# A change to a kernel

A Trainium2 kernel in Tile. Each change is traced through the code before it is run; then its result is given, and at the end why.

## The inputs

From the reference program:

~~~python
D_MODEL = 1024
BATCH = 1
SEQ = 256
DEPTH = 2
DEC_BATCH = 8
DEC_SEQ = 1
PAST_LEN = 256
PAGE_SIZE = 128
HEAD_DIM = D_MODEL // 16
HEADS_PER_GROUP = 4
ATTN_GROUPS = ((128, 1), (512, 4), (2048, 16))
N_GROUPS = len(ATTN_GROUPS)
N_HEADS = N_GROUPS * HEADS_PER_GROUP
ATTN_WIDTH = N_HEADS * HEAD_DIM
POOL_WINDOWS = (2, 4, 8, 16)
POOL_WIDTH = D_MODEL // 4
POOL_GROUP_DIM = POOL_WIDTH // len(POOL_WINDOWS)
POOL_STATE = max(POOL_WINDOWS) - 1
D_FF = ((8 * D_MODEL // 3 + 127) // 128) * 128
N_MOD = 9
IN_WIDTH = 3 * ATTN_WIDTH + POOL_WIDTH + 2 * D_MODEL
EPS = 1e-6
kernel_name = "hybrid_dilated_pool_decoder_step"
_drawn_inputs = setup_inputs
def setup_inputs(seed: int = 0) -> dict:
    key = jax.random.key(seed)
    ks = jax.random.split(key, 32)
    f32 = jnp.float32
    def nrm(k, shape, s):
        return jax.random.normal(k, shape, f32) * s
    def cshape(w):
        return (DEPTH, DEC_BATCH, min(w, PAST_LEN), HEADS_PER_GROUP, HEAD_DIM)
    w0, w1, w2 = ATTN_GROUPS[0][0], ATTN_GROUPS[1][0], ATTN_GROUPS[2][0]
    return {
        'x_prompt': nrm(ks[0], (BATCH, SEQ, D_MODEL), 1.0),
        'x_sample': nrm(ks[1], (DEC_BATCH, DEC_SEQ, D_MODEL), 1.0),
        'cache_k_g0': nrm(ks[2], cshape(w0), 1.0),
        'cache_v_g0': nrm(ks[3], cshape(w0), 1.0),
        'cache_k_g1': nrm(ks[4], cshape(w1), 1.0),
        'cache_v_g1': nrm(ks[5], cshape(w1), 1.0),
        'cache_k_g2': nrm(ks[6], cshape(w2), 1.0),
        'cache_v_g2': nrm(ks[7], cshape(w2), 1.0),
        'state_pool': nrm(ks[8], (DEPTH, DEC_BATCH, POOL_STATE, POOL_WIDTH), 1.0),
        'c_prompt': nrm(ks[9], (BATCH, D_MODEL), 1.0),
        'c_sample': nrm(ks[10], (DEC_BATCH, D_MODEL), 1.0),
        'w_ada': nrm(ks[11], (DEPTH, D_MODEL, N_MOD * D_MODEL), 0.5 * D_MODEL ** -0.5),
        'b_ada': nrm(ks[12], (DEPTH, N_MOD * D_MODEL), 0.02),
        'norm_g': 1.0 + nrm(ks[13], (DEPTH, 3, D_MODEL), 0.02),
        'ffn_w1': nrm(ks[14], (DEPTH, 2, D_MODEL, 2 * D_FF), D_MODEL ** -0.5),
        'ffn_w2': nrm(ks[15], (DEPTH, 2, D_FF, D_MODEL), D_FF ** -0.5),
        'w_in': nrm(ks[16], (DEPTH, D_MODEL, IN_WIDTH), D_MODEL ** -0.5),
        'q_norm_g': 1.0 + nrm(ks[17], (DEPTH, HEAD_DIM), 0.02),
        'k_norm_g': 1.0 + nrm(ks[18], (DEPTH, HEAD_DIM), 0.02),
        'w_oa': nrm(ks[19], (DEPTH, ATTN_WIDTH, D_MODEL), ATTN_WIDTH ** -0.5),
        'pool_w': nrm(ks[20], (DEPTH, len(POOL_WINDOWS), POOL_GROUP_DIM, POOL_GROUP_DIM), POOL_GROUP_DIM ** -0.5),
        'pool_scale': 1.0 + nrm(ks[21], (DEPTH, POOL_WIDTH), 0.02),
        'w_op': nrm(ks[22], (DEPTH, POOL_WIDTH, D_MODEL), POOL_WIDTH ** -0.5),
        'w_out': nrm(ks[23], (DEPTH, D_MODEL, D_MODEL), D_MODEL ** -0.5),
    }
def setup_inputs(seed=0):
    import zlib
    import numpy as np
    out = dict(_drawn_inputs(seed))
    spreads = {}
    factors = {'norm_g': 2.829, 'q_norm_g': 48.531, 'k_norm_g': 8.665, 'pool_scale': 8.0}
    for name, (base, spread) in spreads.items():
        noise = np.random.default_rng([zlib.crc32(name.encode()), seed]).standard_normal(out[name].shape)
        drawn = base * np.exp(spread * noise) if base else spread * noise
        out[name] = __import__('jax').numpy.asarray(drawn.astype(out[name].dtype))
    for name, factor in factors.items():
        out[name] = (out[name] * factor).astype(out[name].dtype)
    return out
~~~

## The kernel

This version passes the check below. Parts that the changes do not touch are left out, as marked.

~~~python
import heapq
from contextlib import ExitStack
import concourse.bass as bass
import concourse.tile as tile
from concourse import mybir
from concourse._compat import with_exitstack
F32 = mybir.dt.float32
F32R = mybir.dt.float32r
I32 = mybir.dt.int32
AF = mybir.ActivationFunctionType
OP = mybir.AluOpType
AX = mybir.AxisListType
PSUM = bass.MemoryType.PSUM
P = 128
D = 1024
KC = 8
FF = 2816
FC = 22
NP = 256
NS = 8
NT = NP + NS
DEPTH = 2
EPS = 1e-6
SEGS = ((0, 32), (32, 16), (48, 4))
PIECES = (([(0, 0, 13)], 0, 13), ([(0, 0, 13)], 13, 13), ([(0, 0, 6), (1, 6, 7)], 26, 13),
          ([(1, 0, 9), (2, 9, 4)], 39, 13))
ADA_RUNS = ((18, 6), (0, 6), (8, 6), (8, 6), (0, 6))
ADA_AT = ((2, 4, 6, 7, 9, 10, 12, 13, 15, 16, 18, 19, 21, 22, 24, 25, 27, 28), (),
          (61, 63, 65, 67, 69, 71, 73, 75), (95, 98, 101, 104, 107, 110, 113, 116), ())
FIRST = ((0, 4), (4, 6), (6, 8))
FIRST_LOADS = (("a", 0), ("w", 0), ("a", 1), ("w", 1), ("w", 2), ("a", 2), ("w", 3))
WARM = ((512, 14), (264, 10), (256, 10), (128, 10), (384, 8), (512, 6))
FIRST_ORDER = (("warm", 8), ("use", 0, 1), ("use", 0, 0), ("warm", 12), ("norm", 0), ("use", 1, 1),
               ("split", 0), ("warm", 3), ("use", 1, 0), ("warm", 1), ("norm", 1), ("mm", 0, 0), ("split", 1),
               ("warm", 3), ("split", 2), ("mm", 1, 0), ("mm", 0, 1), ("use", 2, 1), ("mm", 0, 2),
               ("use", 2, 0), ("mm", 1, 1), ("mm", 1, 2), ("norm", 2), ("mm", 2, 0), ("mm", 2, 2),
               ("mm", 2, 1), ("split", 3))
SLOPES = [2.0 ** (-8.0 * h / 12) for h in range(1, 13)]
C_DIST = 0
C_BO = C_DIST + 3 * 256
C_CNT = C_BO + 36
C_I2 = C_CNT + 2 * 16
C_FM = C_I2 + 64
C_G = C_FM + 2
C_PM = C_G + 16
C_BLK = C_PM + 2
C_NEG = C_BLK + 128
C_SB = C_NEG + 128
C_IW = C_SB + 55
C_LM = C_IW + 2
C_N = C_LM + 1
F_ID = 0
F_C = F_ID + 128
F_N = F_C + KC * 32
R_B = 0
R_G = R_B + DEPTH * 72
R_QG = R_G + DEPTH * 24
R_KG = R_QG + DEPTH
R_PS = R_KG + DEPTH
R_N = R_PS + DEPTH * 2
class Clock:
    LATENCY = 0.35
    def __init__(self):
        self.t, self.n, self.tasks = 0.0, 0, []
        self.free_at = {}
    def free(self, what):
        while self.free_at.get(what, 0.0) > self.t:
            yield min(self.free_at[what] - self.t, 0.3)
    def hold(self, what, eng=None):
        self.free_at[what] = eng.t + self.LATENCY if eng else 1e9
    def spawn(self, gen, delay=0.0):
        self.n += 1
        heapq.heappush(self.tasks, (self.t + delay, self.n, gen))
    def run(self, until):
        while self.tasks and self.tasks[0][0] <= until:
            _, n, gen = heapq.heappop(self.tasks)
            d = next(gen, None)
            if d is not None:
                heapq.heappush(self.tasks, (self.t + d, n, gen))
    def tick(self, dt):
        self.t += dt
        self.run(self.t)
    def drain(self):
        while self.tasks:
            self.t = max(self.t, self.tasks[0][0])
            self.run(self.t)
class Engine:
    def __init__(self, eng, clock, fixed, each):
        self.eng, self.clock, self.fixed, self.each, self.t = eng, clock, fixed, each, 0.0
    def __getattr__(self, name):
        f = getattr(self.eng, name)
        def emit(*a, **k):
            n = 1
            for d in (a[1] if name == "tensor_reduce" else a[0]).shape[1:]:
                n *= d
            self.t = max(self.t, self.clock.t + 0.2) + self.fixed + self.each * n
            return f(*a, **k)
        return emit
    def done(self):
        return max(0.0, self.t - self.clock.t) + Clock.LATENCY
class Weights:
    RAW, HI, LO = 3, 4, 4
    def __init__(self, nc, act, vec, src, extra, raw_pool, hi_pool, lo_pool, on_tile):
        self.nc, self.A, self.V = nc, act, vec
        self.rp, self.hp, self.lp = raw_pool, hi_pool, lo_pool
        self.on_tile, self.bufs = on_tile, self.HI
        self.src, self.slot, self.tiles = [], [], src.shape[0]
        for t in range(src.shape[0]):
            self.src += extra.get(t, [])
            self.slot.append(len(self.src))
            self.src.append(src[t])
        self.n = len(self.src)
        self.raw, self.hi, self.lo = {}, {}, {}
        self.loaded = self.high = self.low = self.seen = 0
    def load_to(self, n):
        while self.loaded < min(n, self.n):
            t = self.rp.tile([P, 16 * 128], F32, name="wraw")
            self.nc.sync.dma_start(t, self.src[self.loaded])
            self.raw[self.loaded] = t
            self.loaded += 1
    def half(self, i):
        return self.raw[self.slot[i // 2]][:, (i % 2) * 1024:(i % 2) * 1024 + 1024]
    def high_to(self, n):
        while self.high < min(n, 2 * self.tiles):
            i = self.high
            self.load_to(self.slot[i // 2] + 1)
            self.hi[i] = self.hp.tile([P, 1024], F32R, name="whi", bufs=self.bufs)
            self.A.copy(self.hi[i], self.half(i))
            self.high += 1
    def low_to(self, n):
        while self.low < min(n, 4 * self.tiles):
            i, c = self.low // 2, self.low % 2 * 512
            self.high_to(i + 1)
            if c == 0:
                self.lo[i] = self.lp.tile([P, 1024], F32R, name="wlo", bufs=self.bufs)
            self.V.tensor_tensor(self.lo[i][:, c:c + 512], self.half(i)[:, c:c + 512],
                                         self.hi[i][:, c:c + 512].bitcast(F32), op=OP.subtract)
            self.low += 1
    def get(self, b, ahead=True):
        t, i = b // 16, b // 8
        if ahead:
            while self.seen <= t:
                self.on_tile(self.seen)
                self.seen += 1
            self.high_to(i + self.HI)
            self.low_to(b // 4 + 2 * self.LO - 2)
            self.load_to(self.slot[t] + self.RAW)
        c = (b % 8) * 128
        return self.hi[i][:, c:c + 128], self.lo[i][:, c:c + 128]
@with_exitstack
def decoder_step_kernel(ctx: ExitStack, tc: tile.TileContext, wts, ada0, ada, xin, first_in, consts_in, sel_in,
                        params_in, poolw_in, ksamp, vsamp, state, cg0, cg1, cg2, cpool,
                        yout, rows_out, og0, og1, og2, opool):
    nc = tc.nc
    pool = lambda name, bufs, **kw: ctx.enter_context(tc.tile_pool(name=name, bufs=bufs, **kw))
    cst = pool("cst", 1)
    modp = pool("modp", 2)
    hp = pool("hp", 1)
    rawp = pool("rawp", Weights.RAW)
    hip = pool("hip", Weights.HI)
    lop = pool("lop", Weights.LO)
    adap = pool("adap", 2)
    sml = pool("sml", 2)
    ps_mm = pool("ps_mm", 3, space=PSUM)
    ps_ada = pool("ps_ada", 1, space=PSUM)
    ps_sc = pool("ps_sc", 2, space=PSUM)
    ps_tr = pool("ps_tr", 1, space=PSUM)
    ps_oo = pool("ps_oo", 1, space=PSUM)
    ctx.enter_context(tc.manual_schedule())
    clock = Clock()
    V = Engine(nc.vector, clock, 0.12, 1.04e-3)
    A = Engine(nc.scalar, clock, 0.15, 0.86e-3)
    G = Engine(nc.gpsimd, clock, 0.15, 2.2e-3)
    fc = cst.tile([P, F_N], F32, name="fc")
    nc.scalar.dma_start(fc, first_in)
    par = cst.tile([P, R_N], F32, name="par")
    nc.scalar.dma_start(par, params_in)
    x = cst.tile([P, KC, NT], F32, name="x")
    cc = cst.tile([P, C_N], F32, name="cc")
    hs = cst.tile([P, 12, P], F32R, name="hs")
    nc.gpsimd.dma_start(hs, sel_in)
    ident = fc[:, F_ID:F_ID + 128]
    ones_d = cst.tile([P, P], F32, name="ones_d")
    G.memset(ones_d, 1.0 / D)
    sc_t = fc[:, F_C:F_C + KC * 32].rearrange("p (k t) -> p k t", t=32)
    A.activation(sc_t, sc_t, AF.Silu)
    qg8 = cst.tile([P, DEPTH], F32, name="qg8")
    cst1 = ones_d[:, 0:1]
    acc = cst.tile([P, 288], F32, name="acc")
    G.memset(acc[:, NT:288], 1.0)
    mods = [modp.tile([P, 9, KC, 9], F32, name="mods") for _ in range(DEPTH)]
    ada_order = [(l, k, q) for l in range(DEPTH) for k in range(9) for q in range(4)][8:]
    in_stream, in_fill = [], []
    for n, (s_, f_) in enumerate(ADA_RUNS):
        in_stream.append([ada_order.pop(0) for _ in range(s_)])
        in_fill += [ada_order.pop(0) for _ in range(f_)]
    ada_raw = []
    ada_acc = {}
    def ada_src(l, k, q):
        return ada[(l * 9 + k) * 4 + q - 8]
    def ada_load(n, pool_, tag, bufs):
        for _ in range(n):
            if in_fill:
                a = in_fill.pop(0)
                t = pool_.tile([P, 2, 4, 256], F32, name="araw", tag=tag, bufs=bufs)
                nc.sync.dma_start(t, ada_src(*a).rearrange("p (k c n) -> p k c n", k=2, c=4))
                ada_raw.append((a, t))
    def ada_acc_tile(q, ps_pool, tag):
        if q == 0:
            ada_acc["pa"] = ps_pool.tile([P, 256], F32, name="pa", tag=tag)
        return ada_acc["pa"]
    def ada_use(n, ps_pool, tag):
        done = []
        for _ in range(min(n, len(ada_raw))):
            (l, k, q), t = ada_raw.pop(0)
            pa = ada_acc_tile(q, ps_pool, tag)
            for r in range(2):
                for c in range(4):
                    nc.tensor.matmul(pa[32 * c:32 * c + 32], sc_t[:, 2 * q + r], t[:, r, c],
                                     start=(q + r == 0), stop=(q == 3 and r == 1), tile_position=(0, 32 * c))
            clock.t += 0.93
            if q == 3:
                done.append((l, k, 0, KC, pa))
        return done
    def ada_extra(s_, a):
        ada_raw.insert(0, (a, W.raw.pop(s_).rearrange("p (k c n) -> p k c n", k=2, c=4)))
        done = ada_use(1, ps_ada, "pa")
        yield 1.5
        for d in done:
            ada_finish(*d)
    def ada_steps(l, k, m0, m1, pa):
        n = m1 - m0
        tt = sml.tile([P, KC, 32], F32, name="tt", bufs=1)
        V.transpose(tt[:, 0:n].rearrange("p m t -> p (m t)"), pa)
        yield
        dst = mods[l][:, k, m0:m1]
        b = par[:, R_B + l * 72 + k * 8 + m0:R_B + l * 72 + k * 8 + m1]
        V.tensor_tensor(dst, tt[:, 0:n, 0:9], b.unsqueeze(2).to_broadcast([P, n, 9]), op=OP.add)
        yield
        if k % 3 == 1:
            g = par[:, R_G + l * 24 + (k // 3) * 8 + m0:R_G + l * 24 + (k // 3) * 8 + m1]
            V.scalar_tensor_tensor(dst, dst, 1.0, g.unsqueeze(2).to_broadcast([P, n, 9]),
                                           op0=OP.add, op1=OP.mult)
        elif k % 3 == 2:
            V.tensor_scalar(dst, dst, 0.5, None, op0=OP.mult)
    def ada_finish(*args):
        for _ in ada_steps(*args):
            pass
    class Filler:
        def __init__(self, pool_):
            self.pool, self.n, self.step, self.done = pool_, 0, 0, []
            now["fill"] = self
        def load(self):
            if self.n < 2:
                ada_load(1, adap, "araw", 2)
            else:
                ada_load(1, self.pool, "ax", 4)
            self.n += 1
        def use(self):
            self.step += 1
            self.done += ada_use(2, ps_sc, "sc") if self.step < 3 else ada_use(2, ps_ada, "pa")
        def finish(self):
            while self.done:
                ada_finish(*self.done.pop(0))
    now = {}
    copies = []
    for kv in range(2):
        copies.append((og0[kv], cg0[kv]))
        for src, dst in ((cg1, og1), (cg2, og2)):
            for i in range(4):
                copies.append((dst[kv, :, 2 * i:2 * i + 2], src[kv, :, 2 * i:2 * i + 2]))
    copies.append((opool, cpool))
    FILL_AT = {8, 11, 14, 17, 20, 23, 36, 40, 52, 54, 55, 56, 79, 81, 83, 85, 87, 89}
    COPY_AT = ({77, 79, 81}, {25, 27, 29} | set(range(60, 92, 2)))
    def on_tile(t):
        l, u = divmod(t, wts.shape[0] // DEPTH)
        for n, a in enumerate(at_tile.get(t, [])):
            clock.spawn(ada_extra(W.slot[t + 1] - len(at_tile[t]) + n, a), 2.5)
        if u in FILL_AT and "fill" in now:
            now["fill"].load()
        if t == 1:
            nc.sync.dma_start(cc, consts_in)
        if u in COPY_AT[l] and copies:
            o, i = copies.pop(0)
            nc.sync.dma_start(o, i)
    at_tile = {}
    for run, ts in zip(in_stream, ADA_AT):
        for n, t in zip(run, ts):
            at_tile.setdefault(t, []).append(n)
    W = Weights(nc, A, V, wts, {t + 1: [ada_src(*n) for n in v] for t, v in at_tile.items()}, rawp, hip, lop, on_tile)
    def rsqrt(v, y, t, a, side=iter(())):
        V.tensor_scalar(t, v.bitcast(I32), 1, None, op0=OP.logical_shift_right)
# ... lines 293 to 297 left out
        V.tensor_tensor(a, a, v, op=OP.mult)
# ... lines 299 to 301 left out
        V.tensor_tensor(a, y, y, op=OP.mult)
        next(side, None)
        V.tensor_tensor(a, a, v, op=OP.mult)
# ... lines 305 to 307 left out
        V.scalar_tensor_tensor(y, a, 5.0, y, op0=OP.add, op1=OP.mult)
    def sumsq(m):
        if m == 0:
            A.activation(acc[:, 0:NT], x[:, 0], AF.Square)
            return
        sq = sml.tile([P, NT], F32, name="sq", bufs=4)
        A.activation(sq, x[:, m], AF.Square)
        yield 0.0 if m == KC - 1 else A.done()
        V.scalar_tensor_tensor(acc[:, 0:NT], acc[:, 0:NT], EPS * D / P if m == KC - 1 else 0.0, sq,
                                       op0=OP.add, op1=OP.add)
    def rms(side=iter(())):
        ps = ps_oo.tile([P, 288], F32, name="oo")
        nc.tensor.matmul(ps, ones_d, acc, start=True, stop=True)
        vt = sml.tile([P, 9, 32], F32, name="vt", bufs=1)
        next(side, None)
        V.transpose(vt.rearrange("p b r -> p (b r)"), ps)
        return vt
    def rms_rows(vt, side=iter(())):
        y = sml.tile([P, 9], F32, name="ny")
        rsqrt(vt[:, :, 0], y, sml.tile([P, 9], I32, name="nt"), sml.tile([P, 9], F32, name="na"), side)
        rb = sml.tile([P, 9, 32], F32, name="rb", bufs=1)
        rb = rb.rearrange("p b r -> p (b r)")
        V.transpose(rb, y.unsqueeze(2).to_broadcast([P, 9, 32]))
        return rb
    def h_samples(l, i, m0, m1):
        md = mods[l]
        n = m1 - m0
        hs = sml.tile([P, KC, NS], F32, name="hs")[:, 0:n]
        sh = md[:, 3 * i, m0:m1, 1:9]
        V.tensor_tensor(hs, x[:, m0:m1, NP:NT], md[:, 3 * i + 1, m0:m1, 1:9], op=OP.mult)
        rb, hi, lo = yield
        h, lw = hi[:, m0:m1, NP:NT], lo[:, m0:m1, NP:NT]
        V.tensor_tensor(hs, hs, rb[:, NP:NT].unsqueeze(1).to_broadcast([P, n, NS]), op=OP.mult)
        yield
        V.tensor_tensor(h, hs, sh, op=OP.add)
        yield
        V.tensor_tensor(hs, hs, sh, op=OP.add)
        V.tensor_tensor(lw, hs, h.bitcast(F32), op=OP.subtract)
    def h_scale(l, i, m, rb, t):
        V.scalar_tensor_tensor(t, x[:, m, 0:NP], mods[l][:, 3 * i + 1, m, 0:1], rb[:, 0:NP],
                                       op0=OP.mult, op1=OP.mult)
    def h_shift(l, i, m, hi, t):
        A.activation(hi[:, m, 0:NP], t, AF.Identity, bias=mods[l][:, 3 * i, m, 0:1])
    def h_low(l, i, m, hi, lo, t):
        V.scalar_tensor_tensor(lo[:, m, 0:NP], t, mods[l][:, 3 * i, m, 0:1],
                                       hi[:, m, 0:NP].bitcast(F32), op0=OP.add, op1=OP.subtract)
    def new_h():
        return hp.tile([P, KC, NT], F32R, name="h_hi"), hp.tile([P, KC, NT], F32R, name="h_lo")
    def norm_mod(l, i, pool_, fill):
        fill.use()
        smp = h_samples(l, i, 0, KC)
        def before():
            if fill.done and fill.done[0][1] == 3 * i + 1:
                yield from ada_steps(*fill.done.pop(0))
            yield
            next(smp)
        side = before()
        vt = rms(side)
        fill.use()
        fill.use()
        rb = rms_rows(vt, side)
        hi, lo = new_h()
        smp.send((rb, hi, lo))
        ts = []
        for m in range(KC):
            ts.append(pool_.tile([P, NP], F32, name="ht", tag="ft", bufs=8))
            h_scale(l, i, m, rb, ts[m])
            h_shift(l, i, m, hi, ts[m])
            if m == 0:
                next(smp)
        next(smp, None)
        for m in range(KC):
            h_low(l, i, m, hi, lo, ts[m])
        fill.finish()
        return hi, lo
    def block(ps, b, ah, first, ahead=True):
        wh, wl = W.get(b, ahead)
        nc.tensor.matmul(ps, wh, ah, start=first, stop=False)
        nc.tensor.matmul(ps, wl, ah, start=False, stop=False)
        return wh
    def mm(ps, b, ops):
        n = len(ops)
        for k, (ah, al) in enumerate(ops):
            wh = block(ps, b + k, ah, k == 0)
            nc.tensor.matmul(ps, wh, al, start=False, stop=(k == n - 1))
            clock.tick(0.342)
        return b + n
    def mm_late(chunks, ops):
        n = len(ops)
        held = []
        for k, (ah, al) in enumerate(ops):
            for ps, b in chunks:
                held.append((k, ps, block(ps, b + k, ah, k == 0), al))
        for k, ps, wh, al in held:
            nc.tensor.matmul(ps, wh, al, start=False, stop=(k == n - 1))
        clock.tick(0.34 * n * len(chunks))
        return chunks[-1][1] + n
    def act_table(f):
        t = sml.tile([P, 1], F32, name="tab")
        A.activation(t, cst1, f)
    def acc_tile():
        return ps_mm.tile([P, NT], F32, name="mm")
    def residual(l, k, m, ps):
        g = mods[l][:, k, m]
        t = sml.tile([P, NS], F32, name="rs")
        V.scalar_tensor_tensor(x[:, m, 0:NP], ps[:, 0:NP], g[:, 0:1], x[:, m, 0:NP],
                                       op0=OP.mult, op1=OP.add)
        V.tensor_tensor(t, ps[:, NP:NT], g[:, 1:9], op=OP.mult)
        V.tensor_tensor(x[:, m, NP:NT], x[:, m, NP:NT], t, op=OP.add)
        if not (l == DEPTH - 1 and k == 8):
            clock.spawn(sumsq(m), 0.0 if m == KC - 1 else 0.8)
            clock.run(clock.t)
    def ffn(l, i, b, h, nxt):
        hh, hl = h
        with tc.tile_pool(name="ffn", bufs=1) as fp:
            ah = fp.tile([P, FC, NT], F32R, name="ah")
            al = fp.tile([P, FC, NT], F32R, name="al")
            fill = Filler(fp)
            if not nxt:
                del now["fill"]
            ops = [(hh[:, k], hl[:, k]) for k in range(KC)]
            ready = []
            if l + i == 0:
                ready, b = b, 2 * KC * len(b)
            def gated(c, pg, pu, s, a):
                A.activation(s, pg, AF.Silu)
                V.tensor_tensor(a, s, pu, op=OP.mult)
                yield V.done()
                A.copy(ah[:, c], a)
                yield A.done()
                V.tensor_tensor(al[:, c], a, ah[:, c].bitcast(F32), op=OP.subtract)
            for c in range(FC):
                if c < len(ready):
                    pg, pu = ready[c]
                else:
                    pg, pu = acc_tile(), acc_tile()
                if c < len(ready):
                    pass
                elif c == 0:
                    b = mm_late([(pg, b), (pu, b + KC)], ops)
                else:
                    b = mm(pg, b, ops)
                    b = mm(pu, b, ops)
                s = fp.tile([P, NT], F32, name="fsi", tag="ft", bufs=8)
                a = fp.tile([P, NT], F32, name="fa", tag="ft", bufs=8)
                clock.spawn(gated(c, pg, pu, s, a))
                clock.run(clock.t)
            ops = [(ah[:, k], al[:, k]) for k in range(FC)]
            for m in range(KC):
                py = acc_tile()
                b = mm(py, b, ops)
                residual(l, 3 * i + 2, m, py)
                if not nxt:
                    nc.sync.dma_start(yout[:, m], x[:, m])
            if nxt:
                h = norm_mod(*nxt, fp, fill)
        return b, h
    def mixer(l, b, h):
        hh, hl = h
        mp = ctx.enter_context(ExitStack())
        mp_ = mp.enter_context(tc.tile_pool(name="mix", bufs=1))
        ax = ExitStack()
        at = ax.enter_context(tc.tile_pool(name="att", bufs=1))
        hops = [(hh[:, k], hl[:, k]) for k in range(KC)]
        fill = Filler(None)
        tg = mp_.tile([P, 16, NT], F32, name="tg")
        oh = mp_.tile([P, 6, NT], F32R, name="oh")
        ol = mp_.tile([P, 6, NT], F32R, name="ol")
        ph = mp_.tile([P, 2, NT], F32R, name="ph")
        pl = mp_.tile([P, 2, NT], F32R, name="pl")
        rows = at.tile([P, 14, NT], F32, name="rows")
        qn = tg[:, 10:16]
        n16 = 16 + NP
        sqkv = at.tile([P, 9, 64], F32, name="sqkv")
        yq = at.tile([P, NT], F32, name="yq", tag="z")
        def kv_load(src, i):
            _, s0, n = PIECES[i]
            t = at.tile([P, n * 64], F32, name="kv", bufs=2)
            nc.sync.dma_start(t, src[l, :, s0 * 64:(s0 + n) * 64])
            return t
        def qk_chunk(j, ps, ss):
            dst = qn[:, j] if j < 6 else rows[:, j - 6]
            g = qg8[:, l:l + 1] if j < 6 else par[:, R_KG + l:R_KG + l + 1]
            sq = sml.tile([P, NT], F32, name="sq", bufs=4)
            A.activation(sq, ps, AF.Square)
            A.activation(dst, ps, AF.Copy, scale=g)
            st["sq"].append(sq)
            if j % 4 < 3:
                return
# ... lines 497 to 504 left out
        def qk_norm(ss):
            v = at.tile([P, NT], F32, name="vq", tag="s", bufs=4)
            V.tensor_scalar(v, ss, EPS, None, op0=OP.add)
            t = at.tile([P, NT], I32, name="tq", tag="s", bufs=4)
            rsqrt(v, yq, t, t.bitcast(F32))
            yh, ys = [at.tile([P, NT], F32R, name="yr", tag="s", bufs=4) for _ in range(2)]
# ... lines 511 to 513 left out
            for j0 in range(0, 12, 2):
                yield from clock.free("sc")
                pb = [ps_sc.tile([P, NT], F32, name="sc") for _ in range(2)]
                for e in range(2):
                    nc.tensor.matmul(pb[e], hs[:, j0 + e], ys, start=True, stop=True)
                clock.t += 0.25
                for e in range(2):
                    j = j0 + e
                    dst = qn[:, j] if j < 6 else rows[:, j - 6]
                    V.tensor_tensor(dst, dst, pb[e], op=OP.mult)
                clock.hold("sc", V)
            st["qk"] = True
            start()
        def v_rows():
            vt = st["vt"] = at.tile([P, 2, 768], F32, name="vt")
            for c in range(0, 6, 2):
                yield from clock.free("tr")
                pt = ps_tr.tile([P, 2, 2, 128], F32, name="tr")
                for t in range(2):
                    for e in range(2):
                        nc.tensor.transpose(pt[:, t, e], rows[:, 6 + c + e, t * 128:t * 128 + 128], ident)
                clock.t += 0.65
                A.copy(vt[:, :, c * 128:c * 128 + 256].rearrange("p t (e d) -> p t e d", e=2), pt)
                clock.hold("tr", A)
        def sample():
            for src, c0, t in ((qn, 0, 0), (rows, 0, 3), (rows, 6, 6)):
                z = at.tile([P, 3, 4, 2, NS, 2], F32, name="z", tag="z")
                for e in range(2):
                    fm = cc[:, C_FM + e:C_FM + e + 1]
                    for q in range(2):
                        V.tensor_scalar(z[:, :, :, q, :, e],
                                                src[:, c0 + q:c0 + 6:2, NP:NT].unsqueeze(2).to_broadcast([P, 3, 4, NS]),
                                                fm, None, op0=OP.mult)
                yield V.done()
                yield from clock.free("tr")
                pz = ps_tr.tile([P, 3, 64], F32, name="tr")
# ... lines 550 to 555 left out
            s55 = at.tile([P, 55], F32, name="s55")
# ... lines 557 to 565 left out
            sp = at.tile([P, 3, 64], F32, name="sp")
# ... lines 567 to 569 left out
            m1 = at.tile([P, 1], F32, name="m1")
# ... lines 571 to 573 left out
            pt = ps_tr.tile([P, P], F32, name="tr")
            nc.tensor.transpose(pt, m1.to_broadcast([P, P]), ident)
            mb = at.tile([P, P], F32, name="mb")
            V.tensor_tensor(mb, pt, cc[:, C_NEG:C_NEG + 128], op=OP.add)
            nm = at.tile([P, 1], F32, name="nm")
# ... lines 579 to 581 left out
            p55 = at.tile([P, 55], F32, name="p55")
            l1 = at.tile([P, 1], F32, name="l1")
# ... lines 584 to 586 left out
            pt = ps_tr.tile([P, 1], F32, name="tr")
            nc.tensor.matmul(pt, cc[:, C_BLK:C_BLK + 128], l1, start=True, stop=True)
            rl = at.tile([P, 1], F32, name="rl")
# ... lines 590 to 592 left out
            os = at.tile([P, 3, 64], F32, name="os", tag="sp")
            o2 = at.tile([P, 64], F32, name="o2")
# ... lines 595 to 609 left out
            zo = at.tile([P, 3, 2, 64], F32, name="zo", tag="z")
# ... lines 611 to 614 left out
            po = ps_tr.tile([P, 6, NS], F32, name="tr")
            for g in range(3):
                nc.tensor.matmul(po[:, 2 * g:2 * g + 2].rearrange("p a b -> p (a b)"),
                                 zo[:, g].rearrange("p a b -> p (a b)"),
                                 cc[:, C_G:C_G + 16], start=True, stop=True)
            A.copy(oh[:, :, NP:NT], po)
            clock.hold("tr")
            yield A.done()
            V.tensor_tensor(ol[:, :, NP:NT], po, oh[:, :, NP:NT].bitcast(F32), op=OP.subtract)
            clock.hold("tr", V)
        def prompt(t, hp_):
# ... lines 626 to 630 left out
            s = [at.tile([P, 3, nk * 128], F32, name="s", bufs=4) for _ in range(2)]
            for gs in ((0, 1, 2),) if t == 0 else ((0, 1), (2,)):
                yield from clock.free("sc")
                sc = [ps_sc.tile([P, len(gs), nk * 128], F32, name="sc") for _ in range(2)]
                for i, g in enumerate(gs):
                    c = 2 * g + hp_
                    for e in range(2):
                        r = 64 * e
                        nc.tensor.matmul(sc[e][:, i], qn[r:r + 64, c, q0:q0 + 128], rows[r:r + 64, c, 0:nk * 128],
                                         start=True, stop=True, tile_position=(r, 0))
                clock.t += 0.22 * nk * len(gs) + 0.25
                for i, g in enumerate(gs):
                    d0 = C_DIST + g * 256 + (0 if t else 128)
                    for e in range(2):
                        V.scalar_tensor_tensor(s[e][:, g], cc[:, d0:d0 + nk * 128], -SLOPES[4 * g + 2 * hp_ + e],
                                                       sc[e][:, i], op0=OP.mult, op1=OP.add)
                clock.hold("sc", V)
            st["scored"] += 1
            nm = at.tile([P, 2], F32, name="pnm", bufs=2)
            l1 = at.tile([P, 2], F32, name="pl1", bufs=2)
            rl = at.tile([P, 2], F32, name="prl", bufs=2)
# ... lines 652 to 658 left out
            for e in range(2):
                sf = s[e].rearrange("p g k -> p (g k)")
                for q in range(nk):
                    yield from clock.free("tr")
                    pt = ps_tr.tile([P, 3, 128], F32, name="tr")
# ... lines 664 to 671 left out
            po = ps_oo.tile([P, 4, 128], F32, name="oo")
# ... lines 673 to 684 left out
            of = at.tile([P, 4, 128], F32, name="of", bufs=2)
# ... lines 686 to 695 left out
        def pooling():
            sm = at.tile([P, 2, NS], F32, name="sm")
            sa = at.tile([P, 2, 16 + NT], F32, name="sa")
            sb = at.tile([P, 2, 16 + NP], F32, name="sb")
            n = n16
            u = rows[:, 12:14]
            us = u[:, :, NP:NT]
            G.memset(sa[:, :, 0:16], 0.0)
            G.memset(sb[:, :, 0:16], 0.0)
            A.copy(sa[:, :, 16:17], u[:, :, 0:1])
            V.tensor_tensor(sa[:, :, 17:n], u[:, :, 1:NP], u[:, :, 0:NP - 1], op=OP.add)
            yield V.done()
            V.tensor_tensor(sb[:, :, 16:n], sa[:, :, 16:n], sa[:, :, 14:n - 2], op=OP.add)
# ... lines 709 to 712 left out
            for c in range(2):
                for r, src in ((0, sa), (64, sb)):
                    cnt = cc[r:r + 64, C_CNT + c * 16:C_CNT + c * 16 + 16]
                    V.tensor_tensor(src[r:r + 64, c, 16:32], src[r:r + 64, c, 16:32], cnt, op=OP.mult)
                    V.scalar_tensor_tensor(sa[r:r + 64, c, 16:n], src[r:r + 64, c, 16:n],
                                           cc[r:r + 64, C_IW + c:C_IW + c + 1], u[r:r + 64, c, 0:NP],
                                           op0=OP.mult, op1=OP.subtract)
                yield V.done()
# ... lines 721 to 727 left out
            yield V.done()
            yield from clock.free("sc")
            pp = [ps_sc.tile([P, NT], F32, name="sc") for _ in range(2)]
            for c in range(2):
                nc.tensor.matmul(pp[c], st["pw"][:, c], sa[:, c, 16:], start=True, stop=True)
            clock.t += 0.9
            clock.hold("sc")
            psc = [par[:, R_PS + l * 2 + c:R_PS + l * 2 + c + 1] for c in range(2)]
            for c in range(2):
                A.activation(ph[:, c], pp[c], AF.Copy, scale=psc[c])
            yield A.done()
            for c in range(2):
                V.scalar_tensor_tensor(pl[:, c], pp[c], psc[c], ph[:, c].bitcast(F32),
                                               op0=OP.mult, op1=OP.subtract)
            clock.hold("sc", V)
            st["pool"] = True
        def start():
            if st.get("qk") and st.get("v"):
                clock.spawn(v_rows())
                clock.spawn(sample())
                for i in range(4):
                    clock.spawn(prompt(i // 2, i % 2))
        st = {"scored": 0, "ended": 0, "sq": []}
        kv = []
        def kv_next():
            n = st["kvn"]
            st["kvn"] += 1
            if n < 2 * len(PIECES):
                kv.append((kv_load(ksamp if n < len(PIECES) else vsamp, n % len(PIECES)), clock.t + 6.0))
            yield
        def kv_wait():
            while not kv or kv[0][1] > clock.t:
                yield 0.3
        st["kvn"] = 0
        st["state"] = at.tile([P, 2, NS, 15], F32, name="state")
        nc.gpsimd.dma_start(st["state"], state[l])
        st["pw"] = at.tile([P, 2, P], F32, name="pw")
        nc.gpsimd.dma_start(st["pw"], poolw_in[l])
        ss = ps_oo.tile([P, NT], F32, name="oo")
        two = [acc_tile(), acc_tile()]
        b = mm_late([(two[0], b), (two[1], b + KC)], hops)
        for j in range(36):
            if j < 2:
                ps = two[j]
            else:
                ps = acc_tile()
                b = mm(ps, b, hops)
            if j in (3, 5):
                clock.spawn(kv_next())
            if j == 26:
                while not st.get("qk"):
                    clock.tick(0.2)
                nc.sync.dma_start(rows_out[l], rows)
            if j == 13:
                act_table(AF.Exp)
            if j < 12:
                clock.spawn(qk_chunk(j, ps, ss))
                clock.run(clock.t)
            elif j < 20:
                A.copy(rows[:, j - 6], ps)
                if j == 17:
                    st["v"] = True
                    start()
                if j == 19:
                    clock.spawn(pooling(), 0.5)
            else:
                while j == 30 and st["scored"] < 4:
                    clock.tick(0.2)
                A.activation(tg[:, j - 20], ps, AF.Tanh, scale=0.5)
        while not st.get("pool"):
            clock.tick(0.2)
        for m in range(KC):
            pp = acc_tile()
            b = mm(pp, b, [(ph[:, k], pl[:, k]) for k in range(2)])
            V.scalar_tensor_tensor(tg[:, 8 + m], tg[:, 8 + m], 1.0, pp, op0=OP.add, op1=OP.mult)
        clock.drain()
        ax.close()
        with tc.tile_pool(name="out", bufs=1) as op_:
            fill.pool = op_
            mh, ml = new_h()
            def merged(m):
                V.tensor_tensor(tg[:, m], tg[:, m], tg[:, 8 + m], op=OP.add)
                yield V.done()
                A.copy(mh[:, m], tg[:, m])
                yield A.done()
                V.tensor_tensor(ml[:, m], tg[:, m], mh[:, m].bitcast(F32), op=OP.subtract)
            for m in range(KC):
                pa = acc_tile()
                b = mm(pa, b, [(oh[:, k], ol[:, k]) for k in range(6)])
                V.scalar_tensor_tensor(tg[:, m], tg[:, m], 1.0, pa, op0=OP.add, op1=OP.mult)
                clock.spawn(merged(m))
                clock.run(clock.t)
            mops = [(mh[:, k], ml[:, k]) for k in range(KC)]
            act_table(AF.Silu)
            clock.drain()
            py = [acc_tile(), acc_tile()]
            b = mm_late([(py[0], b), (py[1], b + KC)], mops)
            for m in range(KC):
                if m > 1:
                    py.append(acc_tile())
                    b = mm(py[m], b, mops)
                residual(l, 5, m, py[m])
            h = norm_mod(l, 2, op_, fill)
        mp.close()
        return b, h
    hi, lo = new_h()
    ne = 1 + max(a[1] for op, *a in FIRST_ORDER if op == "mm")
    early = [(acc_tile(), acc_tile())]
    if ne > 1:
        early.append((acc_tile(), ps_tr.tile([P, NT], F32, name="tr")))
    if ne > 2:
        early.append(tuple(ps_sc.tile([P, NT], F32, name="sc") for _ in range(2)))
    with tc.tile_pool(name="start", bufs=1) as sp:
        first = {}
        def first_load(j):
            m0, m1 = FIRST[j]
            for k in (1, 0):
                n = KC * 128 * (m1 - m0)
                t = sp.tile([P, n], F32, name="a0", tag=f"a{n}",
                            bufs=2 * sum(m1 - m0 == b - a for a, b in FIRST))
                o = KC * 256 * m0 + (1 - k) * n
                nc.sync.dma_start(t, ada0[:, o:o + n])
                first[j, k] = t.rearrange("p (k c n) -> p k c n", k=KC, c=4)
        def first_use(j, k):
            m0, m1 = FIRST[j]
            pa = ps_ada.tile([P, 32 * (m1 - m0)], F32, name="pa")
            t = first.pop((j, k))
            for r in range(KC):
                for c in range(4):
                    nc.tensor.matmul(pa[32 * c:32 * c + 32], sc_t[:, r], t[:, r, c],
                                     start=(r == 0), stop=(r == KC - 1), tile_position=(0, 32 * c))
            ada_finish(0, k, m0, m1, pa)
        def first_norm(j):
            m0, m1 = FIRST[j]
# ... lines 862 to 865 left out
            ts = [sp.tile([P, NP], F32, name="ht", bufs=4) for m in range(m0, m1)]
            for m, t in zip(range(m0, m1), ts):
                h_scale(0, 0, m, rb, t)
                h_shift(0, 0, m, hi, t)
            next(smp, None)
            for m, t in zip(range(m0, m1), ts):
                h_low(0, 0, m, hi, lo, t)
        def first_products(j, *tiles):
            for t in tiles:
                for e in range(2):
                    for k in range(*FIRST[j]):
                        ps = early[t][e]
                        wh = block(ps, 16 * t + KC * e + k, hi[:, k], k == 0, False)
                        nc.tensor.matmul(ps, wh, lo[:, k], start=False, stop=(k == KC - 1))
        def first_split(t):
            if t != 2 or ne < 3:
                W.high_to(2 * t + 2)
                W.low_to(4 * t + 4)
                return
            pools = W.hp, W.lp
            W.hp, W.lp, W.bufs = sp, sp, 2
            for n in (5, 6):
                W.high_to(n)
                W.low_to(2 * n)
            W.hp, W.lp, W.bufs = *pools, W.HI
        def warm(n):
            if n:
                pw = ps_oo.tile([P, P], F32, name="oo")
                for _ in range(n):
                    nc.tensor.matmul(pw, ones_d, ones_d, start=True, stop=True)
        nc.sync.dma_start(x, xin)
        for op, j in FIRST_LOADS:
            if op == "a":
                first_load(j)
            else:
                W.load_to(j + 1)
        for m in range(KC):
            for _ in sumsq(m):
                pass
        wr = sp.tile([P, 512], F32R, name="wr")
        G.memset(wr.bitcast(F32), 1.0)
        for n, c in WARM:
            pw = ps_oo.tile([P, n], F32, name="oo")
# ... lines 909 to 914 left out
        for op, *a in FIRST_ORDER:
            {"warm": warm, "use": first_use, "norm": first_norm, "split": first_split, "mm": first_products}[op](*a)
    b, h = early, (hi, lo)
    for l in range(DEPTH):
        b, h = ffn(l, 0, b, h, (l, 1))
        b, h = mixer(l, b, h)
        b, h = ffn(l, 2, b, h, (l + 1, 0) if l + 1 < DEPTH else None)
        if l + 1 == DEPTH:
            for o, i in copies:
# ... lines 924 to 963 left out
def _first(call):
    import numpy as np
    f = np.zeros((P, F_N), np.float32)
    f[:, F_ID:F_ID + 128] = np.eye(P)
    ct = np.zeros((P, KC, 32), np.float32)
    ct[:, :, :9] = call.T.reshape(KC, P, 9).transpose(1, 0, 2)
    f[:, F_C:] = ct.reshape(P, -1)
    return f
def _sample_rows(caches, l):
    import numpy as np
    out = []
    for g, (s0, n) in enumerate(SEGS):
        a = caches[g][l][:, ::(1, 4, 16)[g]]
        a = a.reshape(NS, 4, n, 2, 2, 64).transpose(1, 3, 0, 4, 2, 5)
        out.append(a.reshape(P, n, 64))
    return np.concatenate(out, axis=1)
def kernel(**inputs):
# ... lines 981 to 986 left out
    def blocks(w, order):
        k, m = w.shape
        t = w.reshape(k // P, P, m // P, P)
        return t.transpose(*order)
    def tiles(w):
        w = w.reshape(-1, 16, P, P)
        return w.transpose(0, 2, 1, 3).reshape(-1, P, 2048)
    stream = []
    for l in range(DEPTH):
        for f in range(2):
            w1 = a["ffn_w1"][l, f].reshape(KC, P, 2, FC, P).transpose(3, 2, 0, 1, 4)
            w2 = blocks(a["ffn_w2"][l, f], (2, 0, 1, 3))
            if f == 1:
                stream.append(tiles(blocks(a["w_in"][l], (2, 0, 1, 3))))
                stream.append(tiles(blocks(a["w_op"][l], (2, 0, 1, 3))))
                stream.append(tiles(blocks(a["w_oa"][l], (2, 0, 1, 3))))
                stream.append(tiles(blocks(a["w_out"][l], (2, 0, 1, 3))))
            stream.append(tiles(w1))
            stream.append(tiles(w2))
    wts = np.concatenate(stream, axis=0)
    wa = a["w_ada"].reshape(DEPTH, KC, P, 9, 8, 4, 32)
# ... lines 1008 to 1016 left out
    par[:, R_QG:R_KG] = np.tile(a["q_norm_g"], (1, 2)).T
    par[:, R_KG:R_PS] = np.tile(a["k_norm_g"], (1, 2)).T
# ... lines 1019 to 1047 left out
    for name, v in ins.items():
        v = np.ascontiguousarray(v)
        arrays[f"in_{name}_dram"] = v
        args.append(nc.dram_tensor(f"in_{name}_dram", v.shape, f32, kind="ExternalInput").ap())
    for name, shape in outs.items():
        args.append(nc.dram_tensor(f"out_{name}_dram", shape, f32, kind="ExternalOutput").ap())
# ... lines 1054 to 1057 left out
    y = got["y"].transpose(1, 0, 2).reshape(D, NT).T
    y_p, y_s = y[:NP].reshape(1, NP, D), y[NP:].reshape(NS, 1, D)
    rows = got["rows"].transpose(0, 2, 1, 3).reshape(DEPTH, 14 * P, NT).transpose(0, 2, 1)
    kv = [rows[:, :, :768].reshape(DEPTH, NT, 3, 4, 64), rows[:, :, 768:1536].reshape(DEPTH, NT, 3, 4, 64)]
    u = rows[:, :, 1536:]
    prompt, sample = [], []
    for g in range(3):
        keep = (128, 256, 256)[g]
        for i in range(2):
            prompt.append(kv[i][:, None, NP - keep:NP, g])
            new = kv[i][:, NP:, g][:, :, None]
            old = got[f"og{g}"][i].reshape(DEPTH, NS, (127, 256, 256)[g], 4, 64)
            sample.append(np.concatenate([old, new], axis=2))
    pool_p = u[:, None, NP - 15:NP]
    pool_s = np.concatenate([got["opool"].reshape(DEPTH, NS, 14, 256), u[:, NP:][:, :, None]], axis=2)
    out = [y_p, y_s, *prompt, pool_p, *sample, pool_s]
    return tuple(np.ascontiguousarray(o) for o in out)
~~~

## The check

Each version is built for the chip and then run in the instruction-level simulator with its race detector on. The run must end, and the outputs must be finite and agree with the reference within bounds. A version can fail by a data race, a semaphore race, a deadlock, NaN or inf, wrong values, a read of memory that it has not written, or a refusal by the build. The simulator fills memory that was never written with NaN and refuses most reads of bytes that still belong to an earlier tile. Tile gives a tile its slot at its first write; tiles of one tag take their slots in the order in which the code first writes them, while other ready work may be reordered; a deadlock over slots is found when the kernel is built. The race detector takes semaphore waits and drains, with what follows from them, as order. Queue order serves between TensorE's matmuls and transposes, except in the row-tile case below; on another engine it does not order a compute instruction's write after an earlier compute instruction's read, whatever the distance. It also counts as data races, when nothing orders them, two engines on one PSUM bank and 32-partition quadrant, reads included; two matmuls from different row tiles of one tiling mode into one bank and quadrant; and two Pool instructions in which different Q7 cores both read or both write the same 16 partitions, the cores being counted from each operand's start partition. A wait on an engine's compute instruction covers its earlier compute instructions. Most reads of SBUF or PSUM bytes last written under another tensor's name are refused, padding included.

## Change 1, to the kernel above

~~~diff
--- before.py
+++ after.py
@@ -24,9 +24,9 @@
 SEGS = ((0, 32), (32, 16), (48, 4))
 PIECES = (([(0, 0, 13)], 0, 13), ([(0, 0, 13)], 13, 13), ([(0, 0, 6), (1, 6, 7)], 26, 13),
           ([(1, 0, 9), (2, 9, 4)], 39, 13))
-ADA_RUNS = ((18, 6), (0, 6), (8, 6), (8, 6), (0, 6))
-ADA_AT = ((2, 4, 6, 7, 9, 10, 12, 13, 15, 16, 18, 19, 21, 22, 24, 25, 27, 28), (),
-          (61, 63, 65, 67, 69, 71, 73, 75), (95, 98, 101, 104, 107, 110, 113, 116), ())
+ADA_RUNS = ((15, 7), (0, 7), (5, 7), (10, 7), (0, 6))
+ADA_AT = ((4, 6, 7, 9, 11, 13, 15, 16, 18, 20, 22, 23, 25, 27, 29), (),
+          (61, 64, 67, 70, 73), (95, 97, 99, 101, 103, 106, 109, 112, 115, 118), ())
 FIRST = ((0, 4), (4, 6), (6, 8))
 FIRST_LOADS = (("a", 0), ("w", 0), ("a", 1), ("w", 1), ("w", 2), ("a", 2), ("w", 3))
 WARM = ((512, 14), (264, 10), (256, 10), (128, 10), (384, 8), (512, 6))
@@ -209,11 +209,16 @@
         if q == 0:
             ada_acc["pa"] = ps_pool.tile([P, 256], F32, name="pa", tag=tag)
         return ada_acc["pa"]
-    def ada_use(n, ps_pool, tag):
+    def ada_use(n, ps_pool=None):
         done = []
         for _ in range(min(n, len(ada_raw))):
             (l, k, q), t = ada_raw.pop(0)
-            pa = ada_acc_tile(q, ps_pool, tag)
+            if ps_pool:
+                pa = ada_acc_tile(q, ps_pool, "pa")
+            elif len(ada_raw) >= 3 - q:
+                pa = ada_acc_tile(q, ps_sc, "sc")
+            else:
+                pa = ada_acc_tile(q, ps_ada, "pa")
             for r in range(2):
                 for c in range(4):
                     nc.tensor.matmul(pa[32 * c:32 * c + 32], sc_t[:, 2 * q + r], t[:, r, c],
@@ -224,7 +229,7 @@
         return done
     def ada_extra(s_, a):
         ada_raw.insert(0, (a, W.raw.pop(s_).rearrange("p (k c n) -> p k c n", k=2, c=4)))
-        done = ada_use(1, ps_ada, "pa")
+        done = ada_use(1, ps_ada)
         yield 1.5
         for d in done:
             ada_finish(*d)
@@ -248,17 +253,16 @@
             pass
     class Filler:
         def __init__(self, pool_):
-            self.pool, self.n, self.step, self.done = pool_, 0, 0, []
+            self.pool, self.n, self.done = pool_, 0, []
             now["fill"] = self
         def load(self):
             if self.n < 2:
                 ada_load(1, adap, "araw", 2)
             else:
-                ada_load(1, self.pool, "ax", 4)
+                ada_load(1, self.pool, "ax", 5)
             self.n += 1
-        def use(self):
-            self.step += 1
-            self.done += ada_use(2, ps_sc, "sc") if self.step < 3 else ada_use(2, ps_ada, "pa")
+        def use(self, n):
+            self.done += ada_use(n)
         def finish(self):
             while self.done:
                 ada_finish(*self.done.pop(0))
@@ -270,7 +274,7 @@
             for i in range(4):
                 copies.append((dst[kv, :, 2 * i:2 * i + 2], src[kv, :, 2 * i:2 * i + 2]))
     copies.append((opool, cpool))
-    FILL_AT = {8, 11, 14, 17, 20, 23, 36, 40, 52, 54, 55, 56, 79, 81, 83, 85, 87, 89}
+    FILL_AT = {8, 11, 14, 17, 20, 23, 26, 36, 40, 53, 54, 55, 56, 57, 77, 79, 81, 83, 85, 87, 89}
     COPY_AT = ({77, 79, 81}, {25, 27, 29} | set(range(60, 92, 2)))
     def on_tile(t):
         l, u = divmod(t, wts.shape[0] // DEPTH)
@@ -354,17 +358,16 @@
     def new_h():
         return hp.tile([P, KC, NT], F32R, name="h_hi"), hp.tile([P, KC, NT], F32R, name="h_lo")
     def norm_mod(l, i, pool_, fill):
-        fill.use()
+        fill.use(2)
         smp = h_samples(l, i, 0, KC)
         def before():
-            if fill.done and fill.done[0][1] == 3 * i + 1:
+            if fill.done:
                 yield from ada_steps(*fill.done.pop(0))
             yield
             next(smp)
         side = before()
         vt = rms(side)
-        fill.use()
-        fill.use()
+        fill.use(5)
         rb = rms_rows(vt, side)
         hi, lo = new_h()
         smp.send((rb, hi, lo))
~~~

### Trace

1. The hunks, in order.
- `ADA_RUNS`, `ADA_AT`: new split of the 64 ada quarters between stream and fill, and new tile indices for the stream.
- `ada_use`: picks `ps_sc`/"sc" or `ps_ada`/"pa" from `len(ada_raw)`.
- `ada_extra`: tag argument dropped, still `ps_ada`/"pa".
- `Filler`: `step` removed, tag "ax" goes from 4 to 5 bufs, `use(n)`.
- `FILL_AT`: 21 entries instead of 18.
- `norm_mod`: `use(2)` then `use(5)`; `before` loses the test on `3 * i + 1`.

2. Counts. Runs: 22+7+12+17+6 = 64, equal to 72−8. `ADA_AT` lengths 15, 0, 5, 10, 0 match the stream counts. Number the quarters n = 36l+4k+q, starting at 8.
- Run 0: stream 8–22, fill 23–29.
- Run 1: fill 30–36.
- Run 2: stream 37–41, fill 42–48.
- Run 3: stream 49–58, fill 59–65.
- Run 4: fill 66–71.

3. Tile ranges per layer. A tile holds 16 blocks. ffn0: w1 352 blocks (u 0–21), w2 176 (22–32). w_in 288 (33–50), w_op 16 (51), w_oa 48 (52–54), w_out 64 (55–58). ffn2: 59–91. So 92 tiles per layer.
- Fills in ffn0: 8…26, seven. Mixer: 36, 40, 53–57, seven. ffn2: 77…89, seven.
- `in_fill` has 34 items: 7, 7, 7, 7, 6. Layer 1's mixer makes seven `load` calls, and the last finds `in_fill` empty. The last ffn deletes `now["fill"]`. Each norm consumes up to 2+5 = 7, which empties `ada_raw`.
- Can the mixer's third load meet `self.pool` None? `fill.pool = op_` is set before the w_oa loop. `on_tile` fires only for `self.seen <= t`, and u=53 lies in w_oa. The pool is set.
- Stream tiles 4–29 lie in ffn0 of layer 0, 61–73 in ffn2 (59–91), and 95–118 give u 3–26 in layer 1's ffn0.

4. Slots of "ax". Each phase has two "araw" tiles and at most five "ax" tiles, equal to bufs 2 and 5. No load waits for a slot of its own phase. The two "araw" slots were freed at the previous norm.

5. Are modulations ready before their readers?
- L0 k=2 (8–11): the last quarter is at t=9, and `residual(0,2,…)` starts near tile 23. k3 and k4 end at n=19 (t=23); the extra runs 2.5+1.5 clock units later. A tile is about 16/3·… at least 16×0.342 = 5.5 units, so it is finished long before the norm.
- L0 k5 ends at 23 (norm 0,1), k6 and k7 at 27 and 31, k8 at 35 (norm 0,2).
- L1 k0 ends at 39 (stream), k1 at 43, k2 at 47, k3 at 51, k4 at 55 (t=109), k5 at 59, k6 at 63, k7 at 67, k8 at 71.
- `W.raw.pop(s_)` happens 2.5 units after `on_tile(t)`. In the same `get`, `load_to(self.slot[t] + self.RAW)` has covered slot[t]+1, which is the extra's index `W.slot[t + 1] - 1`. The key exists.

6. Norm (0,1). `ada_raw` = 23..29.
- `use(2)`: n=23 (k5, q3) reuses `ada_acc["pa"]`, in "pa" since n=20, and is done. n=24 (k6, q0): five remain, 5 ≥ 3, so it takes "sc".
- `before` pops k5 and runs `ada_steps`. The first `next(side)` in `rms` issues the transpose of pa. The later steps come through `rsqrt`; one `next(side, None)` is printed and the others lie in lines left out. k5 has three segments like k%3==1 (transpose, add, scale), so the number of `next` calls needed before `next(smp)` is unchanged from the longer path of the old code.
- `use(5)`: 25–27 finish k6 in "sc". n=28 (k7, q0): one remains, 1 < 3, so it takes a new "pa". The previous "pa" reader, the transpose, was traced in `rms` already, so the single slot is released without a cycle.
- `fill.finish()` reads k6. k7 stays open in "pa" across the mixer. The printed mixer lines allocate nothing from `ps_ada`, and no stream extra falls in tiles 33–58.

7. Norm (0,2). `ada_raw` = 30..36.
- `use(2)`: 30 and 31 finish k7 in "pa". `before` finishes it ahead of `next(smp)`, which reads `md[:, 7]`.
- `use(5)`: n=32 (k8, q0) has four left and takes "sc". n=36 (L1 k0, q0) has none left and takes "pa". The stream then continues 37–39 through `ada_acc["pa"]`, the same tile; n=40 opens a new "pa" after the finish of 39, two tiles earlier.

8. Norm (1,0). `ada_raw` = 42..48. Extras are inserted at the front and popped at once, so order holds while fills wait.
- `use(2)`: 42 and 43 finish k1, which `before` handles. k0 was finished in the stream.
- `use(5)`: k2 goes to "sc", 48 (k3, q0) to "pa". Stream 49–51 completes it.

9. Norm (1,1), fills 59..65, repeats step 6: k5 done first, k6 in "sc", k7 q0 and q1 in "pa". Norm (1,2), fills 66..71: k7 finishes in `use(2)`; n=68 has three left, 3 ≥ 3, so "sc", and `min(5, 4)` ends at 71. Every norm opens one "sc" tile and closes it in `fill.finish()`.

10. Accumulation. `start=(q + r == 0)` is set per column tile `pa[32 * c:32 * c + 32]`. The Trainium skill, "PSUM — Partial Sum Buffer", states that the first-matmul flag clears bits for one bank and the written quadrants only. A group left open in "pa" owns its bank, since `ps_ada` has its own tile; no other start touches it. No partial sum is read mid-group.

11. The "tt" tile has bufs 1. Its writers stay sequential: the `before` steps end before `smp.send`, and `fill.finish()` comes later. No extra is spawned near a norm (last at t=29, 73, 118; norms at 32, 91, 124).

12. SBUF. One "ax" slot is 2·4·256·4 = 8192 bytes per partition, so the ffn and out pools grow by 8 KiB. Total during ffn, in bytes per partition:
- rawp 24576, hip 16384, lop 16384, adap 16384, hp 16896, modp 5184: 95808.
- cst: x 8448, fc 1536, cc about 5170 (C_N = 1234, so 4936), hs 6144, par 800, ones 512, acc 1152, qg8 32: about 23560.
- sml: tt 1024, sq 4224, vt and rb 2304, hs 512, small tiles about 350: about 8420.
- ffn: ah and al 46464, ft 8448, ax 40960: 95872.
- Sum about 223660 bytes, or 218.4 KiB. Before the change it was about 215470, or 210.4 KiB.
The Trainium skill, "SBUF — State Buffer", gives 224 KiB active and about 208 KiB (212992 bytes) after the descriptor scratch. The passing version already exceeds 212992 by this sum, so that figure is not the binding limit here, or "whi" and "wlo" cost is counted rightly and the limit is nearer 229376. Recheck of the large terms: 3×8192, 4×4096 twice, 2×8192, 2×8448, 22×264×4×2; all stand. The new total lies about 5700 bytes under 229376. The exact limit is set in lines left out or in the builder. The out phase holds mix 33792 plus out 40960+8192 = 82944, below the ffn pool.

13. Weighing. Order, slots, banks and readiness all close: steps 6–9 show each modulation finished before its first read. The riskiest new access is the "pa" allocation inside one norm (n=28), closed by `next(side, None)` in `rms`, which issues the transpose that releases the slot. The open risk is the 8 KiB of SBUF growth, which fits the 224 KiB partition with a small margin but depends on an unseen reserve. A pass is forecast, with a build refusal as the main alternative.

Verdict before the run: it passes the check (chance of passing: 62 in 100).

### Result

The version was refused by the build.

~~~text
ValueError: Not enough space for pool "ffn" with 93.625 kb per partition, max_allocated=0 in MemoryType.SB. There was 90.875 kb per partition left
  Pool allocated at kernel.py:425
  line 1058, in kernel: decoder_step_kernel(tc, *args)
~~~

## Trying a fix

The build refuses pool "ffn" at 93.625 kb per partition with 90.875 kb left, 2.75 kb too much. In "ffn", `ah` and `al` take 46464 bytes, tag "ft" 8 × 1056 = 8448, and "ax" 5 × 8192 = 40960: together 95872 bytes, which is 93.625 kb. The line `ada_load(1, self.pool, "ax", 5)` set it off; four "ax" slots give 85.625 kb. A repair has to supply a seventh 8192-byte tile without a new slot. In an ffn the seventh load comes at u 26 or 89, after w1 ended at u 21 or 80, so `h_lo` (8448 bytes) has no reader left until the norm writes it anew. Trimming "ft" is worse: `norm_mod` keeps eight `ht` tiles alive. The mixer's `ml` is busy, so its "out" pool keeps five.

~~~diff
--- before.py
+++ after.py
@@ -255,10 +255,13 @@
         def __init__(self, pool_):
             self.pool, self.n, self.done = pool_, 0, []
+            self.ffn = pool_ is not None
             now["fill"] = self
         def load(self):
             if self.n < 2:
                 ada_load(1, adap, "araw", 2)
+            elif self.ffn and self.n == 6:
+                ada_load(1, hp, "h_lo", 1)
             else:
-                ada_load(1, self.pool, "ax", 5)
+                ada_load(1, self.pool, "ax", 4 if self.ffn else 5)
             self.n += 1
         def use(self, n):
~~~

"ffn" falls to 85.625 kb, under 90.875. "mix" and "out" together need 33792 + 49152 = 82944 bytes, which also fits. The borrowed `h_lo` slot waits only for w1 matmuls already issued. Its own matmuls come in `fill.use(5)`, before the norm writes the new `h_lo`, so no wait forms a cycle. The main risks are that tag "h_lo" does not match the default made from the name, or a fault that the refusal hid. Chance of passing: 85 in 100.

The patched version passed the check.

The run confirms that "ffn" and "out" now fit and that the seventh quarter may sit in `h_lo`; the patched version was not run on a chip. The patch cures the refusal and gives up "ffn"'s fifth "ax" slot. "A repair has to supply a seventh 8192-byte tile without a new slot" is too strong: any 2816 bytes freed would fit, for instance from "ft" with `ht` moved to slots that exist already.

## Why change 1 failed

A pool must fit in the SBUF that the resident pools leave per partition, and the builder counts every tag at its bufs times its largest tile. Before the change four "ax" slots left "ffn" 5376 bytes to spare, less than one 8192-byte slot. With step 12's resident sums, about 127790 bytes, the budget is likely near 220850, between the roughly 208 KiB and the 224 KiB that step 12 cites.

On a chip. The build refuses this version, so no program exists and nothing reaches a chip.

The trace in hindsight. Step 12 counted "ffn" exactly but chose the wrong limit: "The new total lies about 5700 bytes under 229376." The passing total of about 215470 proved only that the budget is at least that much. The step dropped the 208 KiB figure and measured against the full 224 KiB, which assumes a reserve under about 5700 bytes.

The printed `nc.gpsimd.dma_start(hs, sel_in)` is a software-descriptor DMA, and the page cited in that step reserves SBUF for the descriptor rings, so a zero reserve was unsupported. With the budget somewhere between 215470 and 229376, the new 223660 sat above more than half of that range. Step 13 named a build refusal only as the alternative to a fit "with a small margin" and should have ranked it first. The patched version brings the "ffn" phase back to the passing total.

In step 7, "two tiles earlier" is false: n=39 is at tile 67 and n=40 at tile 70, three apart.

To carry over. When a change enlarges what SBUF must hold at one time, the total that passed gives only a lower bound on the builder's budget. A new total between that bound and the full 224 KiB is not shown to fit, since a reserve comes off the partition first.
